# A change to a kernel

A Trainium2 kernel in raw Bass for eight cores. Each change is traced through the code before it is run; then its result is given, and at the end why.

## The inputs

From the reference program:

~~~python
D_MODEL = 1024
BATCH = 2
SEQ = 8192
DEPTH = 1
PLE_DIM = 256
HEAD_DIM = 64
N_ATTN_HEADS = 8
D_ATTN = N_ATTN_HEADS * HEAD_DIM
D_CONV = D_MODEL // 2
D_MIX = D_ATTN + D_CONV
D_IN = 3 * D_ATTN + 2 * D_CONV
CONV_WIDTH = 31
ROPE_DIM = HEAD_DIM // 4
ROPE_THETA = 500000.0
DILATED_PATTERNS = ((128, 1), (512, 4), (2048, 16))
ATTN_BLOCK = 128
N_KEYS = 128
N_EXPERTS = N_KEYS * N_KEYS
PEER_HEADS = 8
PEER_TOPK = 16
D_KEY = 256
PEER_BLOCK = 128
EPS = 1e-6
def setup_inputs(seed: int = 0) -> dict:
    key = jax.random.key(seed)
    ks = jax.random.split(key, 20)
    nrm = lambda k, shape, scale: jax.random.normal(k, shape, jnp.float32) * scale
    gain = lambda k, shape: 1.0 + 0.02 * jax.random.normal(k, shape, jnp.float32)
    return {
        "x": nrm(ks[0], (BATCH, SEQ, D_MODEL), 1.0),
        "p": nrm(ks[1], (DEPTH, BATCH, SEQ, PLE_DIM), 1.0),
        "positions": jnp.broadcast_to(jnp.arange(SEQ, dtype=jnp.int32), (BATCH, SEQ)),
        "norm_mix": gain(ks[2], (DEPTH, D_MODEL)),
        "w_in": nrm(ks[3], (DEPTH, D_MODEL, D_IN), D_MODEL ** -0.5),
        "conv_w": nrm(ks[4], (DEPTH, CONV_WIDTH, D_CONV), CONV_WIDTH ** -0.5),
        "conv_b": nrm(ks[5], (DEPTH, D_CONV), 0.02),
        "conv_ln_g": gain(ks[6], (DEPTH, D_CONV)),
        "conv_ln_b": nrm(ks[7], (DEPTH, D_CONV), 0.02),
        "g_attn_out": gain(ks[8], (DEPTH, D_ATTN)),
        "g_conv_out": gain(ks[9], (DEPTH, D_CONV)),
        "w_out": nrm(ks[10], (DEPTH, D_MIX, D_MODEL), D_MIX ** -0.5),
        "norm_ffn": gain(ks[11], (DEPTH, D_MODEL)),
        "peer_wq": nrm(ks[12], (DEPTH, D_MODEL, PEER_HEADS * D_KEY), D_MODEL ** -0.5),
        "sub_keys": nrm(ks[13], (DEPTH, 2, N_KEYS, D_KEY // 2), (D_KEY // 2) ** -0.5),
        "expert_u": nrm(ks[14], (DEPTH, N_EXPERTS, D_MODEL), D_MODEL ** -0.5),
        "expert_v": nrm(ks[15], (DEPTH, N_EXPERTS, D_MODEL), PEER_HEADS ** -0.5),
        "norm_ple": gain(ks[16], (DEPTH, D_MODEL)),
        "w_ple_gate": nrm(ks[17], (DEPTH, D_MODEL, D_MODEL), D_MODEL ** -0.5),
        "w_ple_proj": nrm(ks[18], (DEPTH, PLE_DIM, D_MODEL), PLE_DIM ** -0.5),
        "final_norm": gain(ks[19], (D_MODEL,)),
    }
~~~

## The kernel

This version passes the check below. Parts that the changes do not touch are left out, as marked.

~~~python
import contextlib
import numpy as np
import concourse.bass as bass
import concourse.mybir as mybir
from concourse.bass_utils import run_bass_kernel_spmd
F32 = mybir.dt.float32
BF16 = mybir.dt.bfloat16
I32 = mybir.dt.int32
U32 = mybir.dt.uint32
AF = mybir.ActivationFunctionType
ALU = mybir.AluOpType
AX = mybir.AxisListType
NCORES = 8
D = 1024
TOK = 2048
HALO = 2048
NT = TOK // 128
NTH = (TOK + HALO) // 128
EPS = 1e-6
PATTERNS = ((128, 1), (512, 4), (2048, 16))
TWO_PI = 6.283185307179586
C1 = 6.28125
C2 = TWO_PI - C1
NB, NDG = 12, 8
def bc(ap, shape):
    return ap.to_broadcast(list(shape))
def build_program():
    nc = bass.Bass("TRN2", target_bir_lowering=False)
    def dt_in(name, shape, dt=F32):
        return nc.dram_tensor(name, list(shape), dt, kind="ExternalInput").ap()
    T = {}
    T["xh"] = dt_in("xh", [NTH * 128, D])
    T["pos_tm"] = dt_in("pos_tm", [128, NTH], I32)
    T["hv"] = dt_in("hv", [128, 1])
    T["invf"] = dt_in("invf", [128, 8])
    T["ident"] = dt_in("ident", [128, 128])
    T["w_in"] = dt_in("w_in", [D, 2560])
    T["g_mix"] = dt_in("g_mix", [128, 8])
    T["mask2"] = dt_in("mask2", [128, 2, 128])
    T["cw"] = dt_in("cw", [128, 4, 31])
    T["convb"] = dt_in("convb_r", [128, 512])
    T["lng"] = dt_in("lng_r", [128, 512])
    T["lnb"] = dt_in("lnb_r", [128, 512])
    T["g_y"] = dt_in("g_y", [128, 8])
    T["w_out"] = dt_in("w_out", [D, D])
    T["out"] = nc.dram_tensor("out", [TOK, D], F32, kind="ExternalOutput").ap()
    T["od"] = nc.dram_tensor("od", [3, TOK, 520], F32, kind="Internal").ap()
    T["h1d"] = nc.dram_tensor("h1d", [TOK, D], F32, kind="Internal").ap()
    T["p_own"] = dt_in("p_own", [TOK, 256])
    T["w_pq"] = dt_in("w_pq", [D, 2048])
    T["skT"] = dt_in("skT", [128, 2, 128])
    T["w_g"] = dt_in("w_g", [D, D])
    T["w_p"] = dt_in("w_p", [256, D])
    T["g_ffn"] = dt_in("g_ffn_r", [128, D])
    T["g_ple"] = dt_in("g_ple", [128, 8])
    T["fn"] = dt_in("fn_r", [128, D])
    T["iota"] = dt_in("iota16", [128, 16])
    T["euv"] = dt_in("euv", [16384, 2 * D])
    T["euvb"] = nc.dram_tensor("euvb", [16384, 2 * D], BF16, kind="Internal").ap()
    T["vd"] = nc.dram_tensor("vd", [NTH * 128, 520], BF16, kind="Internal").ap()
    with contextlib.ExitStack() as outer:
        T["ident_f"] = outer.enter_context(nc.sbuf_tensor("ident_f", [128, 128], F32))
        T["ident_b"] = outer.enter_context(nc.sbuf_tensor("ident_b", [128, 128], BF16))
        T["hv_sb"] = outer.enter_context(nc.sbuf_tensor("hv_sb", [128, 1], F32))
        T["s_ecast"] = outer.enter_context(nc.semaphore("s_ecast"))
        with contextlib.ExitStack() as mid:
            T["qT"] = mid.enter_context(nc.sbuf_tensor("qT", [128, 2, 4, TOK], BF16))
            T["kT"] = mid.enter_context(nc.sbuf_tensor("kT", [128, 4, NTH * 128], BF16))
            T["gluT"] = mid.enter_context(nc.sbuf_tensor("gluT", [128, 4, 128 + TOK], BF16))
            phase_project(nc, T)
            phase_attend(nc, T)
            phase_mix(nc, T)
        phase_peer(nc, T)
    return nc
def phase_project(nc, T):
    with contextlib.ExitStack() as st:
        def sb(name, shape, dt=F32):
            return st.enter_context(nc.sbuf_tensor(name, list(shape), dt))
        def ps(name, shape, dt=F32):
            return st.enter_context(nc.psum_tensor(name, list(shape), dt))
        sems = []
        def sem(name):
            sems.append(st.enter_context(nc.semaphore("A_" + name)))
            return sems[-1]
        qT, kT, gluT = T["qT"], T["kT"], T["gluT"]
        ident_f, ident_b, hv = T["ident_f"], T["ident_b"], T["hv_sb"]
        xh, vd, w_in = T["xh"], T["vd"], T["w_in"]
        W = sb("W_in_bf", [128, 8, 2560], BF16)
        gmix = sb("gmix", [128, 8])
        pos_i = sb("pos_i", [128, NTH], I32)
        pos_f = sb("pos_f", [128, NTH])
        invf = sb("invf_sb", [128, 8])
        ang = sb("ang", [128, NTH, 8])
        sinT = sb("sinT", [128, NTH, 8])
        cosT = sb("cosT", [128, NTH, 8])
        tmpa = [sb(f"tmpa{i}", [128, NTH, 8]) for i in range(2)]
        tmpn = sb("tmpn", [128, NTH, 8])
        tmpi = sb("tmpi", [128, NTH, 8], I32)
        xt = [sb(f"xt{i}", [128, D]) for i in range(2)]
        junk = sb("junk", [128, D], BF16)
        ss = [sb(f"ss{i}", [128, 1]) for i in range(2)]
        rt = [sb(f"rt{i}", [128, 1]) for i in range(2)]
        rstd = [sb(f"rstd{i}", [128, 1]) for i in range(2)]
        xs = [sb(f"xs{i}", [128, D], BF16) for i in range(2)]
        xnT = [sb(f"xnT{i}", [128, 8, 128], BF16) for i in range(2)]
        zc = sb("zc", [128, 1024])
        zb = sb("zb", [128, 1024], BF16)
        rtmp = [sb(f"rtmp{i}", [128, 16, 8]) for i in range(4)]
        vt = [sb(f"vt{i}", [128, 8, 65], BF16) for i in range(2)]
        sg = sb("sg", [128, 512])
        glu = sb("glu", [128, 512], BF16)
        pst = [ps(f"pst{i}", [128, 8, 128], BF16) for i in range(2)]
        ps_qk = ps("ps_qk", [128, 1024])
        ps_v = ps("ps_v", [128, 512])
        ps_ag = ps("ps_ag", [128, 1024])
        pst2 = ps("pst2", [128, 8, 128], BF16)
        s_const, s_qzero, s_w, s_identb = sem("const"), sem("qzero"), sem("w"), sem("identb")
        s_trig, s_sin = sem("trig"), sem("sin")
        s_xt, s_vd = [sem("xt0"), sem("xt1")], [sem("vd0"), sem("vd1")]
        s_sq, s_rt, s_rstd, s_xs, s_xst, s_xnT = sem("sq"), sem("rt"), sem("rstd"), sem("xs"), sem("xst"), sem("xnT")
        s_qk, s_v, s_ag = sem("qk"), sem("v"), sem("ag")
        s_zc, s_vcopy, s_vone, s_vown, s_sg, s_glu = sem("zc"), sem("vcopy"), sem("vone"), sem("vown"), sem("sg"), sem("glu")
        s_rope, s_zcast, s_zb, s_zt, s_gt = sem("rope"), sem("zcast"), sem("zb"), sem("zt"), sem("gt")
        s_q, s_k, s_gluT = sem("q"), sem("k"), sem("gluT")
        FIRST_CONV = NT - 1
        def conv_no(i):
            return i - FIRST_CONV
        with nc.Block() as block:
            @block.sync
            def _(sp):
                sp.dma_start(out=ident_f[:], in_=T["ident"][:, :]).then_inc(s_const, 16)
                sp.dma_start(out=hv[:], in_=T["hv"][:, :]).then_inc(s_const, 16)
                sp.dma_start(out=gmix[:], in_=T["g_mix"][:, :]).then_inc(s_const, 16)
                sp.dma_start(out=pos_i[:], in_=T["pos_tm"][:, :]).then_inc(s_const, 16)
                sp.dma_start(out=invf[:], in_=T["invf"][:, :]).then_inc(s_const, 16)
                def load_x(i):
                    if i >= 2:
                        sp.wait_ge(s_sq, i - 1)
                        sp.wait_ge(s_xs, i - 1)
                    sp.dma_start(out=xt[i % 2][:], in_=xh[i * 128:(i + 1) * 128, :]).then_inc(s_xt[i % 2], 16)
                load_x(0)
                for i in range(NTH):
                    if i + 1 < NTH:
                        load_x(i + 1)
                    sp.wait_ge(s_vcopy, i + 1)
                    if i < NT:
                        sp.wait_ge(s_vone, i + 1)
                    else:
                        sp.wait_ge(s_vown, i - NT + 1)
                    sp.dma_start(out=vd[i * 128:(i + 1) * 128, :], in_=vt[i % 2][:].rearrange("p h e -> p (h e)")).then_inc(s_vd[i % 2], 16)
                sp.wait_ge(s_vd[0], 16 * (NTH // 2))
                sp.wait_ge(s_vd[1], 16 * (NTH // 2))
            @block.gpsimd
            def _(pool):
                pool.memset(qT[:, 0, :, :], 0.0).then_inc(s_qzero, 1)
                pool.memset(qT[:, 1, :, :], 0.0).then_inc(s_qzero, 1)
                for c in range(8):
                    for hh in range(2):
                        pool.dma_start(out=W[:, c, hh * 1280:(hh + 1) * 1280],
                                       in_=w_in[c * 128:(c + 1) * 128, hh * 1280:(hh + 1) * 1280]).then_inc(s_w, 16)
                pool.wait_ge(s_sin, 2)
                for i in range(NTH):
                    own = i >= NT
                    lo, nh = (0, 16) if own else (512, 8)
                    if own:
                        if i >= 2:
                            pool.wait_ge(s_vd[i % 2], 16 * (i // 2))
                        pool.memset(vt[i % 2][:, :, 64:65], 1.0).then_inc(s_vown, 1)
                    zv = zc[:, lo:1024].rearrange("p (h e) -> p h e", e=64)
                    cs = bc(cosT[:, i, :].unsqueeze(1), [128, nh, 8])
                    sn = bc(sinT[:, i, :].unsqueeze(1), [128, nh, 8])
                    z1, z2 = zv[:, :, 0:8], zv[:, :, 8:16]
                    pool.wait_ge(s_zc, i + 1)
                    if i:
                        pool.wait_ge(s_zb, 2 * i)
                    pool.tensor_tensor(out=rtmp[0][:, 0:nh, :], in0=z1, in1=cs, op=ALU.mult).then_inc(s_rope, 1)
                    pool.tensor_tensor(out=rtmp[1][:, 0:nh, :], in0=z2, in1=sn, op=ALU.mult).then_inc(s_rope, 1)
                    pool.tensor_tensor(out=rtmp[2][:, 0:nh, :], in0=z2, in1=cs, op=ALU.mult).then_inc(s_rope, 1)
                    pool.tensor_tensor(out=rtmp[3][:, 0:nh, :], in0=z1, in1=sn, op=ALU.mult).then_inc(s_rope, 1)
            @block.vector
            def _(dve):
                dve.wait_ge(s_const, 80)
                dve.tensor_copy(out=ident_b[:], in_=ident_f[:]).then_inc(s_identb, 1)
                dve.tensor_copy(out=pos_f[:], in_=pos_i[:]).then_inc(s_trig, 1)
                dve.wait_ge(s_trig, 1)
                dve.tensor_tensor(out=ang[:], in0=bc(pos_f[:].unsqueeze(2), [128, NTH, 8]),
                                  in1=bc(invf[:].unsqueeze(1), [128, NTH, 8]), op=ALU.mult).then_inc(s_trig, 1)
                for n, shift in enumerate((0.0, np.pi / 2)):
                    a, t0 = tmpa[n], 2 + 10 * n
                    dve.wait_ge(s_trig, t0)
                    dve.tensor_scalar(out=a[:], in0=ang[:], scalar1=float(shift), scalar2=None, op0=ALU.add).then_inc(s_trig, 1)
                    dve.wait_ge(s_trig, t0 + 1)
                    dve.tensor_scalar(out=tmpn[:], in0=a[:], scalar1=1.0 / TWO_PI, scalar2=0.5, op0=ALU.mult, op1=ALU.add).then_inc(s_trig, 1)
                    dve.wait_ge(s_trig, t0 + 2)
                    dve.tensor_copy(out=tmpi[:], in_=tmpn[:]).then_inc(s_trig, 1)
                    dve.wait_ge(s_trig, t0 + 3)
                    dve.tensor_copy(out=tmpn[:], in_=tmpi[:]).then_inc(s_trig, 1)
                    dve.wait_ge(s_trig, t0 + 4)
                    dve.scalar_tensor_tensor(out=a[:], in0=tmpn[:], scalar=-C1, in1=a[:], op0=ALU.mult, op1=ALU.add).then_inc(s_trig, 1)
                    dve.wait_ge(s_trig, t0 + 5)
                    dve.scalar_tensor_tensor(out=a[:], in0=tmpn[:], scalar=-C2, in1=a[:], op0=ALU.mult, op1=ALU.add).then_inc(s_trig, 1)
                    dve.wait_ge(s_trig, t0 + 6)
                    dve.tensor_scalar(out=tmpn[:], in0=a[:], scalar1=-np.pi, scalar2=TWO_PI, op0=ALU.is_lt, op1=ALU.mult).then_inc(s_trig, 1)
                    dve.wait_ge(s_trig, t0 + 7)
                    dve.tensor_tensor(out=a[:], in0=a[:], in1=tmpn[:], op=ALU.add).then_inc(s_trig, 1)
                    dve.wait_ge(s_trig, t0 + 8)
                    dve.tensor_scalar(out=tmpn[:], in0=a[:], scalar1=np.pi, scalar2=-TWO_PI, op0=ALU.is_gt, op1=ALU.mult).then_inc(s_trig, 1)
                    dve.wait_ge(s_trig, t0 + 9)
                    dve.tensor_tensor(out=a[:], in0=a[:], in1=tmpn[:], op=ALU.add).then_inc(s_trig, 1)
                for n in range(2):
                    dve.wait_ge(s_trig, 22 + n)
                    dve.tensor_scalar(out=tmpa[n][:], in0=tmpa[n][:], scalar1=-3.14159, scalar2=3.14159, op0=ALU.max, op1=ALU.min).then_inc(s_trig, 1)
                def norm(i):
                    b = i % 2
                    dve.wait_ge(s_rt, i + 1)
                    dve.reciprocal(out=rstd[b][:], in_=rt[b][:]).then_inc(s_rstd, 1)
                    dve.wait_ge(s_xt[b], 16 * (i // 2 + 1))
                    dve.wait_ge(s_rstd, i + 1)
                    if i >= 2:
                        dve.wait_ge(s_xst, i - 1)
                    dve.tensor_scalar(out=xs[b][:], in0=xt[b][:], scalar1=rstd[b][:, 0:1], scalar2=None, op0=ALU.mult).then_inc(s_xs, 1)
                    dve.wait_ge(s_xst, i + 1)
                    if i >= 2:
                        dve.wait_ge(s_v, i - 1)
                        if i - 2 >= FIRST_CONV:
                            dve.wait_ge(s_ag, conv_no(i - 2) + 1)
                    dve.tensor_tensor(out=xnT[b][:], in0=pst[b][:], in1=bc(gmix[:].unsqueeze(2), [128, 8, 128]), op=ALU.mult).then_inc(s_xnT, 1)
                norm(0)
                for i in range(NTH):
                    own = i >= NT
                    lo, nh = (0, 16) if own else (512, 8)
                    if i + 1 < NTH:
                        norm(i + 1)
                    if not own:
                        if i >= 2:
                            dve.wait_ge(s_vd[i % 2], 16 * (i // 2))
                        dve.tensor_copy(out=vt[i % 2][:, :, 64:65], in_=bc(hv[:].unsqueeze(1), [128, 8, 1])).then_inc(s_vone, 1)
                    if i >= FIRST_CONV:
                        j = conv_no(i)
# ... lines 240 to 255 left out
                    dve.tensor_copy(out=kT[:, :, i * 128:(i + 1) * 128], in_=pst2[:, 4:8, :]).then_inc(s_k, 1)
            @block.scalar
            def _(act):
                for n, dst in enumerate((sinT, cosT)):
                    act.wait_ge(s_trig, 23 + n)
                    act.activation(out=dst[:], in_=tmpa[n][:], func=AF.Sin).then_inc(s_sin, 1)
                def square(i):
                    b = i % 2
                    act.wait_ge(s_xt[b], 16 * (i // 2 + 1))
                    act.activation(out=junk[:], in_=xt[b][:], func=AF.Square, accum_out=ss[b][:]).then_inc(s_sq, 1)
                    act.wait_ge(s_sq, i + 1)
                    if i >= 2:
                        act.wait_ge(s_rstd, i - 1)
                    act.activation(out=rt[b][:], in_=ss[b][:], func=AF.Sqrt, scale=1.0 / D, bias=EPS).then_inc(s_rt, 1)
                square(0)
                for i in range(NTH):
                    own = i >= NT
                    lo = 0 if own else 512
                    vb = i % 2
                    if i + 1 < NTH:
                        square(i + 1)
                    act.wait_ge(s_qk, i + 1)
                    if i:
                        act.wait_ge(s_zcast, i)
                        act.wait_ge(s_rope, 4 * i)
                    act.copy(out=zc[:, lo:1024], in_=ps_qk[:, lo:1024]).then_inc(s_zc, 1)
                    pv3 = ps_v[:, :].rearrange("p (h e) -> p h e", e=64)
                    act.wait_ge(s_v, i + 1)
                    if i >= 2:
                        act.wait_ge(s_vd[vb], 16 * (i // 2))
                    if own:
                        act.activation(out=vt[vb][:, :, 0:64], in_=pv3, func=AF.Copy).then_inc(s_vcopy, 1)
                    else:
                        act.wait_ge(s_const, 80)
                        act.activation(out=vt[vb][:, :, 0:64], in_=pv3, func=AF.Copy, scale=hv[:, 0:1]).then_inc(s_vcopy, 1)
                    if i >= FIRST_CONV:
                        j = conv_no(i)
                        act.wait_ge(s_ag, j + 1)
                        if j:
                            act.wait_ge(s_glu, j)
                        act.activation(out=sg[:], in_=ps_ag[:, 512:1024], func=AF.Sigmoid).then_inc(s_sg, 1)
                    if own:
                        o = i - NT
                        act.wait_ge(s_zt, i + 1)
                        act.wait_ge(s_qzero, 2)
                        act.activation(out=qT[0:64, 0, :, o * 128:(o + 1) * 128], in_=pst2[0:64, 0:4, :], func=AF.Copy).then_inc(s_q, 1)
                        act.activation(out=qT[64:128, 1, :, o * 128:(o + 1) * 128], in_=pst2[64:128, 0:4, :], func=AF.Copy).then_inc(s_q, 1)
                    if i >= FIRST_CONV:
                        j = conv_no(i)
                        act.wait_ge(s_gt, j + 1)
                        act.copy(out=gluT[:, :, j * 128:(j + 1) * 128], in_=pst2[:, 0:4, :]).then_inc(s_gluT, 1)
            @block.tensor
            def _(pe):
                pe.wait_ge(s_identb, 1)
                def transpose_x(i):
                    b = i % 2
                    pe.wait_ge(s_xs, i + 1)
                    if i >= 2:
                        pe.wait_ge(s_xnT, i - 1)
                    for c in range(7):
                        pe.transpose(out=pst[b][:, c, :], in_=xs[b][:, c * 128:(c + 1) * 128], identity=ident_b[:])
                    pe.transpose(out=pst[b][:, 7, :], in_=xs[b][:, 896:1024], identity=ident_b[:]).then_inc(s_xst, 1)
                def slab(i, out, col0):
                    for c in range(8):
                        mm = pe.matmul(out, lhsT=xnT[i % 2][:, c, :], rhs=W[:, c, col0:col0 + 512], start=(c == 0), stop=(c == 7))
                    return mm
                transpose_x(0)
                for i in range(NTH):
                    own = i >= NT
                    if i + 1 < NTH:
                        transpose_x(i + 1)
                    if i == 0:
                        pe.wait_ge(s_w, 256)
                    pe.wait_ge(s_xnT, i + 1)
                    if i:
                        pe.wait_ge(s_zc, i)
                    if own:
                        slab(i, ps_qk[:, 0:512], 0)
                    slab(i, ps_qk[:, 512:1024], 512).then_inc(s_qk, 1)
                    if i:
                        pe.wait_ge(s_vcopy, i)
                    slab(i, ps_v[:, :], 1024).then_inc(s_v, 1)
                    if i >= FIRST_CONV:
                        j = conv_no(i)
                        if j:
                            pe.wait_ge(s_glu, j)
                        slab(i, ps_ag[:, 0:512], 1536)
                        slab(i, ps_ag[:, 512:1024], 2048).then_inc(s_ag, 1)
                    pe.wait_ge(s_zb, 2 * (i + 1))
                    if i:
                        pe.wait_ge(s_k, i)
                        if i - 1 >= FIRST_CONV:
                            pe.wait_ge(s_gluT, conv_no(i - 1) + 1)
                    for c in range(0 if own else 4, 8):
                        mm = pe.transpose(out=pst2[:, c, :], in_=zb[:, c * 128:(c + 1) * 128], identity=ident_b[:])
                    mm.then_inc(s_zt, 1)
                    if i >= FIRST_CONV:
                        j = conv_no(i)
                        pe.wait_ge(s_glu, j + 1)
                        pe.wait_ge(s_k, i + 1)
                        for c in range(4):
                            mm = pe.transpose(out=pst2[:, c, :], in_=glu[:, c * 128:(c + 1) * 128], identity=ident_b[:])
                        mm.then_inc(s_gt, 1)
        nc.clear_and_free_semaphores(sems)
        nc.all_engine_barrier()
def phase_attend(nc, T):
    with contextlib.ExitStack() as st:
        def sb(name, shape, dt=F32):
            return st.enter_context(nc.sbuf_tensor(name, list(shape), dt))
        def ps(name, shape, dt=F32):
            return st.enter_context(nc.psum_tensor(name, list(shape), dt))
        sems = []
        def sem(name):
            sems.append(st.enter_context(nc.semaphore("B_" + name)))
            return sems[-1]
        qT, kT, vd, od = T["qT"], T["kT"], T["vd"], T["od"]
        vp = sb("vp", [128, 32, 520], BF16)
        mask_f = sb("mask_f", [128, 2, 128])
        mask_b = sb("mask_b", [128, 2, 128], BF16)
        e_sb = [sb(f"e_sb{i}", [128, 4, 2, 128], BF16) for i in range(2)]
        pT = [sb(f"pT{i}", [128, 4, 2, 128], BF16) for i in range(2)]
        o_sb = [sb(f"o_sb{i}", [128, 520]) for i in range(2)]
        ps_s = [ps(f"ps_s{i}", [128, 4, 2, 128]) for i in range(2)]
        ps_o = [ps(f"ps_o{i}", [128, 4, 65]) for i in range(2)]
        s_mask, s_maskb, s_vp = sem("mask"), sem("maskb"), sem("vp")
        s_s, s_e, s_p, s_o, s_ocopy = sem("s"), sem("e"), sem("p"), sem("o"), sem("ocopy")
        s_od = [sem("od0"), sem("od1")]
        blocks = [(pi, d, r, nbq) for pi, (_, d) in enumerate(PATTERNS) for r in range(d) for nbq in range(16 // d, 32 // d)]
        NBLK = len(blocks)
        vp_loads = [4, 8, 24]
        with nc.Block() as block:
            @block.sync
            def _(sp):
                sp.dma_start(out=mask_f[:], in_=T["mask2"][:, :, :]).then_inc(s_mask, 16)
                for pi, (_, d) in enumerate(PATTERNS):
                    vsrc = vd.rearrange("(nbk jk d) f -> jk d nbk f", jk=128, d=d)
                    vpv = vp[:].rearrange("p (r nbk) f -> p r nbk f", r=d)
                    odv = od[pi].rearrange("(nb i d) f -> i d nb f", i=128, d=d)
                    if pi:
                        sp.wait_ge(s_o, 2 * 16 * pi)
                    if d == 1:
                        for g in range(4):
                            sp.dma_start(out=vpv[:, 0, g * 8:(g + 1) * 8, :], in_=vsrc[:, 0, g * 8:(g + 1) * 8, :]).then_inc(s_vp, 16)
                    else:
                        for r in range(d):
                            sp.dma_start(out=vpv[:, r, :, :], in_=vsrc[:, r, :, :]).then_inc(s_vp, 16)
                    for k in range(16 * pi, 16 * pi + 16):
                        _, _, r, nbq = blocks[k]
                        sp.wait_ge(s_ocopy, 2 * (k + 1))
                        sp.dma_start(out=odv[:, r, nbq - 16 // d, :], in_=o_sb[k % 2][:]).then_inc(s_od[k % 2], 16)
                sp.wait_ge(s_od[0], 16 * (NBLK // 2))
                sp.wait_ge(s_od[1], 16 * (NBLK // 2))
            @block.gpsimd
            def _(pool):
                for r in range(16):
                    if r:
                        pool.wait_ge(T["s_ecast"], 16 * r)
                    pool.dma_start(out=T["euvb"][r * 1024:(r + 1) * 1024, :], in_=T["euv"][r * 1024:(r + 1) * 1024, :]).then_inc(T["s_ecast"], 16)
                pool.wait_ge(T["s_ecast"], 256)
            @block.vector
            def _(dve):
                dve.wait_ge(s_mask, 16)
                dve.tensor_copy(out=mask_b[:], in_=mask_f[:]).then_inc(s_maskb, 1)
                dve.wait_ge(s_maskb, 1)
                for k in range(NBLK):
                    for half in range(2):
                        dve.wait_ge(s_e, 2 * k + half + 1)
                        if k:
                            dve.wait_ge(s_o, 2 * (k - 1) + half + 1)
                        dve.tensor_tensor(out=pT[half][:], in0=e_sb[half][:], in1=bc(mask_b[:].unsqueeze(1), [128, 4, 2, 128]),
                                          op=ALU.mult).then_inc(s_p, 1)
            @block.scalar
            def _(act):
                for k in range(NBLK):
                    for half in range(2):
                        act.wait_ge(s_s, 2 * k + half + 1)
                        if k:
                            act.wait_ge(s_p, 2 * (k - 1) + half + 1)
                        act.activation(out=e_sb[half][:], in_=ps_s[half][:], func=AF.Exp, scale=0.125).then_inc(s_e, 1)
                    for half in range(2):
                        act.wait_ge(s_o, 2 * k + half + 1)
                        if k >= 2:
                            act.wait_ge(s_od[k % 2], 16 * (k // 2))
                        act.activation(out=o_sb[k % 2][:, half * 260:(half + 1) * 260], in_=ps_o[half][:].rearrange("p h e -> p (h e)"),
                                       func=AF.Copy).then_inc(s_ocopy, 1)
            @block.tensor
            def _(pe):
                n_vp = 0
                for k, (pi, d, r, nbq) in enumerate(blocks):
                    vpv = vp[:].rearrange("p (r nbk) f -> p r nbk f", r=d)
                    qs = (nbq - 16 // d) * 128 * d + r
                    for half in range(2):
                        if k:
                            pe.wait_ge(s_e, 2 * (k - 1) + half + 1)
                        for hh in range(4):
                            h = half * 4 + hh
                            for kb in range(2):
                                ks = (nbq - 1 + kb) * 128 * d + r
                                mm = pe.matmul(ps_s[half][:, hh, kb, :], lhsT=kT[:, h // 2, ks:ks + 127 * d + 1:d],
                                               rhs=qT[:, h % 2, h // 2, qs:qs + 127 * d + 1:d], start=True, stop=True)
                        mm.then_inc(s_s, 1)
                    if k % 16 == 0:
                        n_vp += (4, 4, 16)[pi]
                        pe.wait_ge(s_vp, 16 * n_vp)
                    for half in range(2):
                        pe.wait_ge(s_p, 2 * k + half + 1)
                        if k:
                            pe.wait_ge(s_ocopy, 2 * (k - 1) + half + 1)
                        for hh in range(4):
                            h = half * 4 + hh
                            for kb in range(2):
                                mm = pe.matmul(ps_o[half][:, hh, :], lhsT=pT[half][:, hh, kb, :], rhs=vpv[:, r, nbq - 1 + kb, h * 65:(h + 1) * 65],
                                               start=(kb == 0), stop=(kb == 1))
                        mm.then_inc(s_o, 1)
        nc.clear_and_free_semaphores(sems)
        nc.all_engine_barrier()
def phase_mix(nc, T):
    with contextlib.ExitStack() as st:
        def sb(name, shape, dt=F32):
            return st.enter_context(nc.sbuf_tensor(name, list(shape), dt))
        def ps(name, shape, dt=F32):
            return st.enter_context(nc.psum_tensor(name, list(shape), dt))
        sems = []
        def sem(name):
            sems.append(st.enter_context(nc.semaphore("C_" + name)))
            return sems[-1]
        gluT, ident_f, ident_b, xh, od, h1d = T["gluT"], T["ident_f"], T["ident_b"], T["xh"], T["od"], T["h1d"]
        Wo = sb("Wo", [128, 8, D], BF16)
        gy = sb("gy", [128, 8])
        cw = sb("cw_sb", [128, 4, 31])
        diagW = sb("diagW", [128, 4, 31, 128], BF16)
        convb = sb("convb", [128, 512])
        lng = sb("lng", [128, 512])
        lnb = sb("lnb", [128, 512])
        o3 = [sb(f"o3_{i}", [128, 3, 520]) for i in range(2)]
# ... lines 491 to 513 left out
        s_yt, s_yT, s_h, s_h1 = sem("yt"), sem("yT"), sem("h"), sem("h1")
        with nc.Block() as block:
            @block.sync
            def _(sp):
                sp.dma_start(out=gy[:], in_=T["g_y"][:, :]).then_inc(s_const, 16)
                sp.dma_start(out=cw[:], in_=T["cw"][:, :, :]).then_inc(s_const, 16)
                sp.dma_start(out=convb[:], in_=T["convb"][:, :]).then_inc(s_const, 16)
                sp.dma_start(out=lng[:], in_=T["lng"][:, :]).then_inc(s_const, 16)
                sp.dma_start(out=lnb[:], in_=T["lnb"][:, :]).then_inc(s_const, 16)
                def load(t):
                    b = t % 2
                    if t >= 2:
                        sp.wait_ge(s_acc, 2 * (t - 1))
                    sp.dma_start(out=o3[b][:], in_=od[:, t * 128:(t + 1) * 128, :].rearrange("a p f -> p a f")).then_inc(s_o3[b], 16)
                    if t >= 2:
                        sp.wait_ge(s_h1, t - 1)
                    sp.dma_start(out=xr[b][:], in_=xh[HALO + t * 128:HALO + (t + 1) * 128, :]).then_inc(s_xr[b], 16)
                load(0)
                for t in range(NT):
                    if t + 1 < NT:
                        load(t + 1)
                    sp.wait_ge(s_h1, t + 1)
                    sp.dma_start(out=h1d[t * 128:(t + 1) * 128, :], in_=h1[t % 2][:]).then_inc(s_h1d[t % 2], 16)
                sp.wait_ge(s_h1d[0], 16 * (NT // 2))
                sp.wait_ge(s_h1d[1], 16 * (NT // 2))
            @block.gpsimd
            def _(pool):
                for c in range(8):
                    pool.dma_start(out=Wo[:, c, :], in_=T["w_out"][c * 128:(c + 1) * 128, :]).then_inc(s_wo, 16)
                pool.wait_ge(s_const, 80)
                for cc in range(4):
                    for j in range(1, 31, 2):
                        pool.tensor_scalar(out=diagW[:, cc, j, :], in0=ident_f[:], scalar1=cw[:, cc, j:j + 1], scalar2=None,
                                           op0=ALU.mult).then_inc(s_diag[1], 1)
                for t in range(NT):
                    pool.wait_ge(s_ln, t + 1)
                    pool.tensor_tensor(out=cs2[:], in0=cs2[:], in1=lng[:], op=ALU.mult).then_inc(s_lng, 1)
                    pool.wait_ge(s_lng, t + 1)
                    pool.tensor_tensor(out=cs2[:], in0=cs2[:], in1=lnb[:], op=ALU.add).then_inc(s_lnb, 1)
            @block.vector
            def _(dve):
                dve.wait_ge(s_const, 80)
                for cc in range(4):
                    for j in range(0, 31, 2):
                        dve.tensor_scalar(out=diagW[:, cc, j, :], in0=ident_f[:], scalar1=cw[:, cc, j:j + 1], scalar2=None,
                                          op0=ALU.mult).then_inc(s_diag[0], 1)
                accf = acc[:].rearrange("p h e -> p (h e)")
                attf = attn[:].rearrange("p h e -> p (h e)")
                for t in range(NT):
                    b = t % 2
                    dve.wait_ge(s_o3[b], 16 * (t // 2 + 1))
                    if t:
                        dve.wait_ge(s_attn, t)
                    dve.tensor_tensor(out=accf, in0=o3[b][:, 0, :], in1=o3[b][:, 1, :], op=ALU.add).then_inc(s_acc, 1)
                    dve.wait_ge(s_acc, 2 * t + 1)
                    dve.tensor_tensor(out=accf, in0=accf, in1=o3[b][:, 2, :], op=ALU.add).then_inc(s_acc, 1)
                    dve.wait_ge(s_acc, 2 * t + 2)
                    dve.reciprocal(out=rden[:], in_=acc[:, :, 64]).then_inc(s_rden, 1)
                    dve.wait_ge(s_rden, t + 1)
                    if t:
                        dve.wait_ge(s_ya, t)
                    dve.tensor_tensor(out=attn[:], in0=acc[:, :, 0:64], in1=bc(rden[:].unsqueeze(2), [128, 8, 64]), op=ALU.mult).then_inc(s_attn, 1)
                    dve.wait_ge(s_art, t + 1)
                    dve.reciprocal(out=sm[2][:], in_=sm[1][:]).then_inc(s_arc, 1)
                    dve.wait_ge(s_arc, t + 1)
                    if t:
                        dve.wait_ge(s_yt, t)
                    dve.tensor_scalar(out=yb[:, 0:512], in0=attf, scalar1=sm[2][:, 0:1], scalar2=None, op0=ALU.mult).then_inc(s_ya, 1)
                    dve.wait_ge(s_conv, t + 1)
                    if t:
                        dve.wait_ge(s_yc, t)
                    dve.tensor_tensor(out=cs[:], in0=ps_c[b][:], in1=convb[:], op=ALU.add).then_inc(s_cs, 1)
                    dve.wait_ge(s_cs, t + 1)
                    dve.bn_stats(out=bst[:], in_=cs[:]).then_inc(s_bst, 1)
                    dve.wait_ge(s_bst, t + 1)
                    dve.bn_aggr(out=mv[:], in_=bst[:]).then_inc(s_mv, 1)
                    dve.wait_ge(s_lrt, t + 1)
                    dve.reciprocal(out=sm[7][:], in_=sm[6][:]).then_inc(s_lrc, 1)
                    dve.wait_ge(s_lrc, t + 1)
                    dve.tensor_scalar(out=cs2[:], in0=cs[:], scalar1=mv[:, 0:1], scalar2=sm[7][:, 0:1], op0=ALU.subtract, op1=ALU.mult).then_inc(s_ln, 1)
                    dve.wait_ge(s_crt, t + 1)
                    dve.reciprocal(out=sm[5][:], in_=sm[4][:]).then_inc(s_crc, 1)
                    dve.wait_ge(s_crc, t + 1)
                    dve.tensor_scalar(out=yb[:, 512:1024], in0=cs[:], scalar1=sm[5][:, 0:1], scalar2=None, op0=ALU.mult).then_inc(s_yc, 1)
                    dve.wait_ge(s_yt, t + 1)
                    if t:
                        dve.wait_ge(s_h, t)
                    dve.tensor_tensor(out=yT[:], in0=ps_t[:], in1=bc(gy[:].unsqueeze(2), [128, 8, 128]), op=ALU.mult).then_inc(s_yT, 1)
                    dve.wait_ge(s_h, t + 1)
                    dve.wait_ge(s_xr[b], 16 * (t // 2 + 1))
                    if t >= 2:
                        dve.wait_ge(s_h1d[b], 16 * (t // 2))
                    dve.tensor_tensor(out=h1[b][:], in0=ps_h[:], in1=xr[b][:], op=ALU.add).then_inc(s_h1, 1)
            @block.scalar
            def _(act):
                attf = attn[:].rearrange("p h e -> p (h e)")
                for t in range(NT):
                    act.wait_ge(s_attn, t + 1)
                    act.activation(out=junk2[:], in_=attf, func=AF.Square, accum_out=sm[0][:]).then_inc(s_asq, 1)
                    act.wait_ge(s_asq, t + 1)
                    act.activation(out=sm[1][:], in_=sm[0][:], func=AF.Sqrt, scale=1.0 / 512, bias=EPS).then_inc(s_art, 1)
                    act.wait_ge(s_mv, t + 1)
                    act.activation(out=sm[6][:], in_=mv[:, 1:2], func=AF.Sqrt, scale=1.0, bias=EPS).then_inc(s_lrt, 1)
                    act.wait_ge(s_lnb, t + 1)
                    act.activation(out=cs[:], in_=cs2[:], func=AF.Silu).then_inc(s_silu, 1)
                    act.wait_ge(s_silu, t + 1)
                    act.activation(out=junk2[:], in_=cs[:], func=AF.Square, accum_out=sm[3][:]).then_inc(s_csq, 1)
                    act.wait_ge(s_csq, t + 1)
                    act.activation(out=sm[4][:], in_=sm[3][:], func=AF.Sqrt, scale=1.0 / 512, bias=EPS).then_inc(s_crt, 1)
            @block.tensor
            def _(pe):
                def conv(t):
                    b = t % 2
                    if t >= 2:
                        pe.wait_ge(s_cs, t - 1)
                    for cc in range(4):
                        if t == 0:
                            pe.wait_ge(s_diag[0], 16 * (cc + 1))
                            pe.wait_ge(s_diag[1], 15 * (cc + 1))
                        for j in range(31):
                            col = 128 + t * 128 - 30 + j
                            mm = pe.matmul(ps_c[b][:, cc * 128:(cc + 1) * 128], lhsT=gluT[:, cc, col:col + 128], rhs=diagW[:, cc, j, :],
                                           start=(j == 0), stop=(j == 30))
                    mm.then_inc(s_conv, 1)
                conv(0)
                for t in range(NT):
                    if t + 1 < NT:
                        conv(t + 1)
                    pe.wait_ge(s_ya, t + 1)
                    pe.wait_ge(s_yc, t + 1)
                    if t:
                        pe.wait_ge(s_yT, t)
                    for c in range(8):
                        mm = pe.transpose(out=ps_t[:, c, :], in_=yb[:, c * 128:(c + 1) * 128], identity=ident_b[:])
                    mm.then_inc(s_yt, 1)
                    if t == 0:
                        pe.wait_ge(s_wo, 128)
                    pe.wait_ge(s_yT, t + 1)
                    if t:
                        pe.wait_ge(s_h1, t)
                    for hf in range(2):
                        for c in range(8):
                            mm = pe.matmul(ps_h[:, hf * 512:(hf + 1) * 512], lhsT=yT[:, c, :], rhs=Wo[:, c, hf * 512:(hf + 1) * 512],
                                           start=(c == 0), stop=(c == 7))
                    mm.then_inc(s_h, 1)
        nc.clear_and_free_semaphores(sems)
        nc.all_engine_barrier()
def phase_peer(nc, T):
    with contextlib.ExitStack() as st:
        def sb(name, shape, dt=F32):
            return st.enter_context(nc.sbuf_tensor(name, list(shape), dt))
        def ps(name, shape, dt=F32):
            return st.enter_context(nc.psum_tensor(name, list(shape), dt))
        sems = []
        def sem(name):
            sems.append(st.enter_context(nc.semaphore("D_" + name)))
            return sems[-1]
        ident_f, ident_b, h1d, euvb = T["ident_f"], T["ident_b"], T["h1d"], T["euvb"]
        Wq = sb("Wq", [128, 8, 2048], BF16)
        Wg = sb("Wg", [128, 8, D], BF16)
# ... lines 674 to 708 left out
        actg = sb("actg", [128, 128])
        sm = [sb(f"dsm{i}", [128, 1]) for i in range(9)]
        junk = sb("junkd", [128, D], BF16)
        uvb = [sb(f"uvb{i}", [128, 2 * D], BF16) for i in range(NB)]
        dg = [sb(f"dg{i}", [128, 128], BF16) for i in range(NDG)]
        h2 = sb("h2", [128, D])
        xn3b = sb("xn3b", [128, D], BF16)
        xn3T = sb("xn3T", [128, 8, 128], BF16)
        sgm = sb("sgm", [128, D])
        pt = [sb(f"pt{i}", [128, 256]) for i in range(3)]
        ptb = sb("ptb", [128, 256], BF16)
        pTT = sb("pTT", [128, 2, 128], BF16)
        ps_t = ps("psd_t", [128, 8, 128], BF16)
        ps_tb = ps("psd_tb", [128, 8, 128], BF16)
        ps_pq = ps("ps_pq", [128, 4, 128])
        ps_sc = ps("ps_sc", [128, 4, 128])
        ps_y = ps("ps_y", [128, D])
        ps_g = ps("ps_g", [128, D])
        s_const, s_sk, s_wq, s_wg, s_wp = sem("const"), sem("sk"), sem("wq"), sem("wg"), sem("wp")
        s_h1t, s_pt, s_out = [sem("h1t0"), sem("h1t1")], [sem("pt0"), sem("pt1"), sem("pt2")], sem("out")
        s_uv = [sem(f"uv{i}") for i in range(NB)]
        s_fsq, s_frt, s_frc, s_xn2, s_xn2b, s_ft, s_xn2T = (sem("fsq"), sem("frt"), sem("frc"), sem("xn2"), sem("xn2b"), sem("ft"),
                                                            sem("xn2T"))
        s_pq, s_pqT, s_sc, s_ssb = sem("pq"), sem("pqT"), sem("sc"), sem("ssb")
        s_top, s_eidx, s_esub, s_exp, s_gate = sem("top"), sem("eidx"), sem("esub"), sem("exp"), sem("gate")
        s_dot, s_gelu, s_actg, s_dg, s_y, s_h2 = sem("dot"), sem("gelu"), sem("actg"), sem("dg"), sem("y"), sem("h2")
        s_bsq, s_brt, s_brc, s_xn3b, s_bt, s_xn3T = sem("bsq"), sem("brt"), sem("brc"), sem("xn3b"), sem("bt"), sem("xn3T")
        s_g, s_sgm, s_ptb, s_ptt, s_pTT, s_p, s_gp, s_h3 = (sem("g"), sem("sgm"), sem("ptb"), sem("ptt"), sem("pTT"), sem("p"),
                                                            sem("gp"), sem("h3"))
        s_osq, s_ort, s_orc, s_outt = sem("osq"), sem("ort"), sem("orc"), sem("outt")
        def pq_step(g, q):
            return 5 + 6 * g + q
        def half_step(hp):
            return 30 + 2 * hp
        def cand_step(h):
            return 64 + 3 * h
        PER_TILE = 16 * 5 + 2 + 8 * 5 + 4 + 6 + 1
        def run(parts, k):
            for p in parts:
                while p[1] is not None and p[1] <= k:
                    p[1] = next(p[0], None)
        def started(gen):
            return [gen, next(gen, None)]
        with nc.Block() as block:
            @block.sync
            def _(sp):
                sp.dma_start(out=skf[:], in_=T["skT"][:, :, :]).then_inc(s_const, 16)
                sp.dma_start(out=gffn[:], in_=T["g_ffn"][:, :]).then_inc(s_const, 16)
                sp.dma_start(out=fnr[:], in_=T["fn"][:, :]).then_inc(s_const, 16)
                sp.dma_start(out=gple[:], in_=T["g_ple"][:, :]).then_inc(s_const, 16)
                sp.dma_start(out=iota[:], in_=T["iota"][:, :]).then_inc(s_const, 16)
                def load(t):
                    if t >= 2:
                        sp.wait_ge(s_h2, t - 1)
                    sp.dma_start(out=h1t[t % 2][:], in_=h1d[t * 128:(t + 1) * 128, :]).then_inc(s_h1t[t % 2], 16)
                    if t >= 3:
                        sp.wait_ge(s_ptb, t - 2)
                    sp.dma_start(out=pt[t % 3][:], in_=T["p_own"][t * 128:(t + 1) * 128, :]).then_inc(s_pt[t % 3], 16)
                load(0)
                for t in range(NT):
                    if t + 1 < NT:
                        load(t + 1)
                    if t:
                        sp.wait_ge(s_outt, t)
                        sp.dma_start(out=T["out"][(t - 1) * 128:t * 128, :], in_=outt[:]).then_inc(s_out, 16)
                sp.wait_ge(s_outt, NT)
                sp.dma_start(out=T["out"][(NT - 1) * 128:NT * 128, :], in_=outt[:]).then_inc(s_out, 16)
                sp.wait_ge(s_out, 16 * NT)
            @block.gpsimd
            def _(pool):
                for c in range(8):
                    pool.dma_start(out=Wq[:, c, :], in_=T["w_pq"][c * 128:(c + 1) * 128, :]).then_inc(s_wq, 16)
                for c in range(8):
                    pool.dma_start(out=Wg[:, c, :], in_=T["w_g"][c * 128:(c + 1) * 128, :]).then_inc(s_wg, 16)
                for c in range(2):
                    pool.dma_start(out=Wp[:, c, :], in_=T["w_p"][c * 128:(c + 1) * 128, :]).then_inc(s_wp, 16)
                for t in range(NT):
                    pool.wait_ge(s_eidx, t + 1)
                    for k in range(128):
                        n = t * 128 + k
                        b = n % NB
                        if n >= NB:
                            pool.wait_ge(s_y, n - NB + 1)
                        pool.indirect_dma_start(out=uvb[b][:], out_offset=None, in_=euvb[:, :],
                                                in_offset=bass.IndirectOffsetOnAxis(ap=eidx[t % 2][:, k:k + 1], axis=0)).then_inc(s_uv[b], 16)
            @block.vector
            def _(dve):
                def top16(src, scr, vout, iout, at):
                    dve.max(out=vout[:, 0:8], in_=src).then_inc(s_top, 1)
                    dve.wait_ge(s_top, at + 1)
                    dve.max_index(out=iout[:, 0:8], in_max=vout[:, 0:8], in_values=src).then_inc(s_top, 1)
                    dve.match_replace(out=scr, in_to_replace=vout[:, 0:8], in_values=src, imm_value=-1e30).then_inc(s_top, 1)
                    dve.wait_ge(s_top, at + 3)
                    dve.max(out=vout[:, 8:16], in_=scr).then_inc(s_top, 1)
                    dve.wait_ge(s_top, at + 4)
                    dve.max_index(out=iout[:, 8:16], in_max=vout[:, 8:16], in_values=scr).then_inc(s_top, 1)
                def front(t):
                    s = t % 2
                    at = t * PER_TILE
                    yield 0
                    dve.wait_ge(s_frt, t + 1)
                    dve.reciprocal(out=sm[2][:], in_=sm[1][:]).then_inc(s_frc, 1)
                    dve.wait_ge(s_frc, t + 1)
                    dve.wait_ge(s_h1t[s], 16 * (t // 2 + 1))
                    if t:
                        dve.wait_ge(s_xn2b, t)
                    dve.scalar_tensor_tensor(out=xn2[:], in0=h1t[s][:], scalar=sm[2][:, 0:1], in1=gffn[:], op0=ALU.mult, op1=ALU.mult).then_inc(s_xn2, 1)
                    for hp in range(16):
                        yield half_step(hp)
                        if hp % 4 == 0:
                            dve.wait_ge(s_ssb, 4 * t + hp // 4 + 1)
                        top16(s_sb[:, hp * 128:(hp + 1) * 128], s2[:, hp * 128:(hp + 1) * 128], v16[:, hp, :], i16[:, hp, :], at + 5 * hp)
                    at += 80
                    yield 62
                    v16v = v16[:].rearrange("p (h two) k -> p h two k", two=2)
                    i16v = i16f[:].rearrange("p (h two) k -> p h two k", two=2)
                    dve.wait_ge(s_top, at)
                    dve.tensor_copy(out=i16f[:], in_=i16[:]).then_inc(s_top, 1)
                    dve.tensor_tensor(out=cand[:], in0=bc(v16v[:, :, 0, :].unsqueeze(3), [128, 8, 16, 16]),
                                      in1=bc(v16v[:, :, 1, :].unsqueeze(2), [128, 8, 16, 16]), op=ALU.add).then_inc(s_top, 1)
                    at += 2
                    dve.wait_ge(s_top, at)
                    for h in range(8):
                        yield cand_step(h)
                        top16(cand[:, h, :, :].rearrange("p a b -> p (a b)"), s2[:, h * 256:(h + 1) * 256], ts[:, h, :], tc[:, h, :], at + 5 * h)
                    at += 40
                    yield 88
                    dve.wait_ge(s_top, at)
                    dve.tensor_single_scalar(out=ta[:], in_=tc[:], scalar=4, op=ALU.logical_shift_right).then_inc(s_top, 1)
                    dve.tensor_single_scalar(out=tb[:], in_=tc[:], scalar=15, op=ALU.bitwise_and).then_inc(s_top, 1)
                    dve.wait_ge(s_top, at + 2)
                    dve.tensor_copy(out=taf[:], in_=ta[:]).then_inc(s_top, 1)
                    dve.tensor_copy(out=tbf[:], in_=tb[:]).then_inc(s_top, 1)
                    at += 4
                    oh = s_sb[:].rearrange("p (h j a) -> p h j a", h=8, j=16)
                    for half, (sel, dst) in enumerate(((taf, i1), (tbf, i2))):
                        yield 90 + 3 * half
                        dve.wait_ge(s_top, at)
                        dve.tensor_tensor(out=oh, in0=bc(sel[:].unsqueeze(3), [128, 8, 16, 16]),
                                          in1=bc(iota[:].unsqueeze(1).unsqueeze(1), [128, 8, 16, 16]), op=ALU.is_equal).then_inc(s_top, 1)
                        yield 91 + 3 * half
                        dve.wait_ge(s_top, at + 1)
                        dve.tensor_tensor(out=oh, in0=oh, in1=bc(i16v[:, :, half, :].unsqueeze(2), [128, 8, 16, 16]), op=ALU.mult).then_inc(s_top, 1)
                        yield 92 + 3 * half
                        dve.wait_ge(s_top, at + 2)
                        dve.reduce_sum(out=dst[:], in_=oh, axis=AX.X).then_inc(s_top, 1)
                        at += 3
                    yield 96
                    dve.wait_ge(s_top, at)
                    dve.scalar_tensor_tensor(out=eidf[:], in0=i1[:].rearrange("p h j -> p (h j)"), scalar=128.0,
                                             in1=i2[:].rearrange("p h j -> p (h j)"), op0=ALU.mult, op1=ALU.add).then_inc(s_top, 1)
                    dve.wait_ge(s_top, at + 1)
                    dve.tensor_copy(out=eidx[s][:], in_=eidf[:]).then_inc(s_eidx, 1)
# ... lines 862 to 916 left out
                run([started(back(NT - 1))], 999)
            @block.scalar
            def _(act):
                def front(t):
# ... lines 921 to 992 left out
                run([started(back(NT - 1))], 999)
            @block.tensor
            def _(pe):
                def front(t):
# ... lines 997 to 1076 left out
def host_inputs(inputs):
# ... lines 1078 to 1093 left out
    shared.update({
# ... lines 1095 to 1106 left out
        "iota16": rep(np.arange(16, dtype=np.float32)),
        "euv": np.concatenate([np.asarray(inputs["expert_u"][0], np.float32), np.asarray(inputs["expert_v"][0], np.float32)], axis=1),
    })
    pp = np.asarray(inputs["p"], np.float32)
# ... lines 1111 to 1127 left out
def kernel(**inputs):
    nc = build_program()
    maps = host_inputs(inputs)
    res = run_bass_kernel_spmd(nc, maps, core_ids=list(range(NCORES)))
    out = np.zeros((2, 8192, D), np.float32)
    for c in range(NCORES):
        b, j = c // 4, c % 4
        out[b, j * TOK:(j + 1) * TOK] = res.results[c]["out"]
    return out
~~~

## The check

Each version is built for the chip and then run in the instruction-level simulator with its race detector on. The run must end, and the outputs must be finite and agree with the reference within bounds. A version can fail by a data race, a semaphore race, a deadlock, NaN or inf, wrong values, a read of memory that it has not written, or a refusal by the build. The simulator fills memory that was never written with NaN and refuses most reads of bytes that still belong to an earlier tile. The race detector takes semaphore waits and drains, with what follows from them, as order. Queue order serves between TensorE's matmuls and transposes, except in the row-tile case below; on another engine it does not order a compute instruction's write after an earlier compute instruction's read, whatever the distance. It also counts as data races, when nothing orders them, two engines on one PSUM bank and 32-partition quadrant, reads included; two matmuls from different row tiles of one tiling mode into one bank and quadrant; and two Pool instructions in which different Q7 cores both read or both write the same 16 partitions, the cores being counted from each operand's start partition. A wait on an engine's compute instruction covers its earlier compute instructions. Most reads of SBUF or PSUM bytes last written under another tensor's name are refused, padding included.

## Change 1, to the kernel above

~~~diff
--- before.py
+++ after.py
@@ -62,7 +62,7 @@
         T["ident_f"] = outer.enter_context(nc.sbuf_tensor("ident_f", [128, 128], F32))
         T["ident_b"] = outer.enter_context(nc.sbuf_tensor("ident_b", [128, 128], BF16))
         T["hv_sb"] = outer.enter_context(nc.sbuf_tensor("hv_sb", [128, 1], F32))
-        T["s_ecast"] = outer.enter_context(nc.semaphore("s_ecast"))
+        T["s_ecast"] = [outer.enter_context(nc.semaphore(f"s_ecast{i}")) for i in range(2)]
         with contextlib.ExitStack() as mid:
             T["qT"] = mid.enter_context(nc.sbuf_tensor("qT", [128, 2, 4, TOK], BF16))
             T["kT"] = mid.enter_context(nc.sbuf_tensor("kT", [128, 4, NTH * 128], BF16))
@@ -159,7 +159,13 @@
                         pool.dma_start(out=W[:, c, hh * 1280:(hh + 1) * 1280],
                                        in_=w_in[c * 128:(c + 1) * 128, hh * 1280:(hh + 1) * 1280]).then_inc(s_w, 16)
                 pool.wait_ge(s_sin, 2)
+                pool.wait_ge(s_w, 256)
                 for i in range(NTH):
+                    if i % 2 == 0:
+                        r = i // 2
+                        if r >= 2:
+                            pool.wait_ge(T["s_ecast"][r % 2], 16 * (r // 2))
+                        pool.dma_start(out=T["euvb"][r * 1024:(r + 1) * 1024, :], in_=T["euv"][r * 1024:(r + 1) * 1024, :]).then_inc(T["s_ecast"][r % 2], 16)
                     own = i >= NT
                     lo, nh = (0, 16) if own else (512, 8)
                     if own:
@@ -405,13 +411,6 @@
                         sp.dma_start(out=odv[:, r, nbq - 16 // d, :], in_=o_sb[k % 2][:]).then_inc(s_od[k % 2], 16)
                 sp.wait_ge(s_od[0], 16 * (NBLK // 2))
                 sp.wait_ge(s_od[1], 16 * (NBLK // 2))
-            @block.gpsimd
-            def _(pool):
-                for r in range(16):
-                    if r:
-                        pool.wait_ge(T["s_ecast"], 16 * r)
-                    pool.dma_start(out=T["euvb"][r * 1024:(r + 1) * 1024, :], in_=T["euv"][r * 1024:(r + 1) * 1024, :]).then_inc(T["s_ecast"], 16)
-                pool.wait_ge(T["s_ecast"], 256)
             @block.vector
             def _(dve):
                 dve.wait_ge(s_mask, 16)
@@ -782,6 +781,8 @@
                     pool.dma_start(out=Wg[:, c, :], in_=T["w_g"][c * 128:(c + 1) * 128, :]).then_inc(s_wg, 16)
                 for c in range(2):
                     pool.dma_start(out=Wp[:, c, :], in_=T["w_p"][c * 128:(c + 1) * 128, :]).then_inc(s_wp, 16)
+                for i in range(2):
+                    pool.wait_ge(T["s_ecast"][i], 128)
                 for t in range(NT):
                     pool.wait_ge(s_eidx, t + 1)
                     for k in range(128):
~~~

### Trace

1. Hunks in order.
 - `build_program`: `T["s_ecast"]` becomes a list of two semaphores, `s_ecast0` and `s_ecast1`, held by `outer`.
 - `phase_project`, Pool: a new `pool.wait_ge(s_w, 256)`. On even `i`, it also gains a casting DRAM-to-DRAM DMA of rows `r*1024:(r+1)*1024` from `euv` to `euvb`, with a wait on `s_ecast[r % 2]` when `r >= 2`.
 - `phase_attend`: the whole Pool function is removed, with its 16 DMAs, its per-chunk waits and its last wait at 256.
 - `phase_peer`, Pool: two waits, `s_ecast[0]` and `s_ecast[1]` at 128, before the gather loop.

2. The semaphore list. Every printed use is indexed: `T["s_ecast"][r % 2]` in project and `T["s_ecast"][i]` in peer. The old scalar uses stood only in the deleted block. Neither member goes into `sems` of any phase, so `nc.clear_and_free_semaphores(sems)` at the end of projection, attention or mix does not clear them in the middle of the count. The cost is one more semaphore. The peer phase names about 65 of its own, against 256 per core. Lines 674 to 708 and the `back` and `front` bodies are partly left out; no use of `s_ecast` in them can be shown or excluded.

3. `pool.wait_ge(s_w, 256)`. Eight chunks times two halves gives 16 DMAs at 16 each, so 256 is exactly the total. Could this wait close a cycle? All 16 are issued earlier on the same Pool queue with nothing between them and the wait except `pool.wait_ge(s_sin, 2)`. `s_sin` comes from ScalarE after `s_trig` reaches 23 and 24, which VectorE produces from the constants alone. The DMAs themselves need nothing from Pool's later work. PE's own wait on `s_w` at `i == 0` is another reader of the same final value. The wait therefore always returns.

4. Chunk numbers. `NTH = (2048 + 2048) // 128 = 32`, so even `i` runs 0, 2, ..., 30 and `r` runs 0 to 15. Rows covered are 0:1024 at the first trip, 7168:8192 at `r = 7` and 15360:16384 at `r = 15`. All 16384 rows of `euvb` are written once, and both slices have 2048 columns. The source is F32 and the destination BF16: a cast, which the Trainium skill, page "DMA: Bandwidth & Descriptors", allows only on the GpSimd queue. The DMA is on `pool`, so the operand pair is legal.

5. Semaphore values by hand.
 - `r = 0`: no wait, `s_ecast[0]` goes to 16.
 - `r = 1`: no wait, `s_ecast[1]` goes to 16.
 - `r = 2`: wait `s_ecast[0] >= 16`, then it climbs to 32.
 - `r = 3`: wait `s_ecast[1] >= 16`, then to 32.
 - `r = 8`: wait `s_ecast[0] >= 64`; chunks 0, 2, 4 and 6 have given exactly 64.
 - `r = 15`: wait `s_ecast[1] >= 112`; chunks 1, 3, ..., 13 are seven, 7 × 16 = 112. It then climbs to 128.

 Could a wait be met by partial increments of two DMAs? The same skill page warns of that when two in flight share a semaphore. Here chunk `r` is issued only after chunk `r - 2`, its predecessor on that semaphore, has fully counted, so at most one DMA per semaphore is outstanding. Two can run together, `r` and `r + 1`, but they have separate counters. Each threshold names one set of increments, which rules out a semaphore race.

6. Memory touched by the two overlapping DMAs. Chunks `r` and `r + 1` write disjoint rows of `euvb` and read `euv`, which is an external input never written. No printed projection, attention or mix line touches either tensor. The neighbours on Pool, the `vt` memset and the four rope products, work on SBUF tensors that this DMA does not use. No pair of accesses remains to order there.

7. Can the new waits stall the projection loop? At `i = 4` Pool blocks on chunk 0 before `pool.wait_ge(s_zc, 5)`. Meanwhile VectorE, which needs `s_rope`, waits, and so do PE and ScalarE behind it. Chunk 0 is already issued and depends on no engine, so Pool resumes. The same holds at `i = 30`, where chunk 12 is awaited. This is delay only. `pool.wait_ge(s_vd[i % 2], 16 * (i // 2))` and `pool.wait_ge(s_zb, 2 * i)` are unchanged, so the protection of `vt` and `rtmp` is as it was.

8. Descriptor volume on the Pool queue. Would two 1024-row DMAs overflow the ring that the skill page on hangs warns about? The 16 `W` loads of 128 rows each stand unawaited on the same queue, 2048 row runs in all, and the new `s_w` wait drains them before the first chunk. Two chunks in flight are 2 × 1024 = 2048 rows. How the cast cuts an 8192-byte source row is not stated by the Trainium skill. The row counts match, which leaves a small doubt and no shown failure.

9. End of projection. Chunks 14 and 15 may still be moving when Pool reaches the end of its projection section. They increment only `s_ecast0` and `s_ecast1`, which are not among the cleared names. The projection DMAs whose semaphores are cleared have waits: `s_w` at 256 on Pool and PE, `s_const` at 80, each `s_xt`, and `s_vd` at 256 per slot on SP. No SBUF is an operand of theirs, so later reuse of SBUF cannot collide with them.

10. The removed attention block. Its waits were on `s_ecast` alone; no B semaphore was incremented or awaited by Pool. Before the barrier at its end, the other four engines of that phase never waited on Pool. `Wo`, whose DMA Pool issues in the mix phase, is still written after the barrier that follows the last attention read. The removed last wait gave "cast done before mix". Does mix read `euvb`? Its printed lines use `od`, `xh`, `h1d`, `w_out` and constants; none is `euvb`.

11. The reader. In peer, `pool.indirect_dma_start(... in_=euvb[:, :] ...)` is the printed read. Before it on the same queue stand `pool.wait_ge(T["s_ecast"][0], 128)` and the same for index 1. Each semaphore receives 8 × 16 = 128 in total, so the waits pass only when all 16 chunks have landed, for any gathered row. The gather is issued after the waits, so the order comes from completion semaphores, not from sharing a queue. The 128 is reachable: every chunk was issued in projection, so no wait hangs here either. The `Wq`, `Wg` and `Wp` DMAs issued before the waits are independent of them.

12. Weighing. No fault was followed to a failure. The riskiest new access is the first peer gather of `euvb` rows belonging to chunks 14 and 15; `pool.wait_ge(T["s_ecast"][i], 128)` closes it. The doubt left is ring capacity with two casts in flight, and the unseen lines. The forecast is that the version passes.

Verdict before the run: it passes the check (chance of passing: 90 in 100).

### Result

The version passed the check. It also gave the right result on a Trainium2 chip.

## Why change 1 passed

A near version failed with a semaphore race:

~~~text
SemaphoreRace: Pool (I-288) waits for semaphore $100 s_ecast >= 16, which can be met by Pool (I-263) (incremented it to 16) and also by Pool (I-275) (incremented it to 32): on hardware the wait may pass after either.
~~~

From that version to this one:

~~~diff
--- before.py
+++ after.py
@@ -63,5 +63,5 @@
         T["ident_b"] = outer.enter_context(nc.sbuf_tensor("ident_b", [128, 128], BF16))
         T["hv_sb"] = outer.enter_context(nc.sbuf_tensor("hv_sb", [128, 1], F32))
-        T["s_ecast"] = outer.enter_context(nc.semaphore("s_ecast"))
+        T["s_ecast"] = [outer.enter_context(nc.semaphore(f"s_ecast{i}")) for i in range(2)]
         with contextlib.ExitStack() as mid:
             T["qT"] = mid.enter_context(nc.sbuf_tensor("qT", [128, 2, 4, TOK], BF16))
@@ -165,6 +165,6 @@
                         r = i // 2
                         if r >= 2:
-                            pool.wait_ge(T["s_ecast"], 16 * (r - 1))
-                        pool.dma_start(out=T["euvb"][r * 1024:(r + 1) * 1024, :], in_=T["euv"][r * 1024:(r + 1) * 1024, :]).then_inc(T["s_ecast"], 16)
+                            pool.wait_ge(T["s_ecast"][r % 2], 16 * (r // 2))
+                        pool.dma_start(out=T["euvb"][r * 1024:(r + 1) * 1024, :], in_=T["euv"][r * 1024:(r + 1) * 1024, :]).then_inc(T["s_ecast"][r % 2], 16)
                     own = i >= NT
                     lo, nh = (0, 16) if own else (512, 8)
@@ -782,5 +782,6 @@
                 for c in range(2):
                     pool.dma_start(out=Wp[:, c, :], in_=T["w_p"][c * 128:(c + 1) * 128, :]).then_inc(s_wp, 16)
-                pool.wait_ge(T["s_ecast"], 256)
+                for i in range(2):
+                    pool.wait_ge(T["s_ecast"][i], 128)
                 for t in range(NT):
                     pool.wait_ge(s_eidx, t + 1)
~~~

The place most likely to break is the flow control of the cast, because two chunk DMAs are now in flight at once. The near version let both count on one semaphore: at `r = 2` it waited for 16 while chunks 0 and 1 were both outstanding. The message names that pair: the wait "can be met by Pool (I-263) (incremented it to 16) and also by Pool (I-275)". That I-263 and I-275 are chunks 0 and 1 follows from the counts in the message: the first two increments of 16 bring the semaphore to 16 and then to 32.

Here `T["s_ecast"][r % 2]` with threshold `16 * (r // 2)` gives each semaphore one outstanding DMA. At `r = 2` only chunk 0 has added to `s_ecast[0]`; at `r = 15` only seven chunks have added to `s_ecast[1]`, 7 × 16 = 112.

The message shows the fault for a wait that asks for only part of what the DMAs in flight on its semaphore add; the Trainium skill's DMA page states for the chip: one semaphore per in-flight slot, not one per stream. The kernel before the change used one semaphore safely because `pool.wait_ge(T["s_ecast"], 16 * r)` drained every earlier chunk before the next was issued.

The reader is covered too: the gathers of `euvb` follow waits for 128 on both semaphores, the full count of 8 × 16 each.

The trace in hindsight. Step 5 decided it: it counted each semaphore's increments and found that "at most one DMA per semaphore is outstanding", which is exactly what the near version lacked. Step 11 closed the reader with 8 × 16 = 128 on each semaphore.

One detail is false: step 7 says that chunk 12 is awaited at `i = 30`, but there `r = 15` and the wait is on `s_ecast[1]` for 112, so chunk 13 is awaited, as step 5 has it; chunk 12 is awaited at `i = 28`. The conclusion of step 7, delay only, is not affected. Step 8 left ring capacity with two casts in flight as a doubt; the simulator and chip runs ended correctly, so that doubt is settled for these shapes. Steps 2 and 12 rested partly on left-out lines.

To carry over. When a change lets a second DMA be in flight on a stream, check for each wait that the DMAs issued on its semaphore by then cannot reach the threshold unless the awaited ones have fully counted, and that the final reader waits for the full total of every semaphore.
